# A change to a kernel

A Trainium2 kernel in Tile for eight cores. Each change is traced through the code before it is run; then its result is given, and at the end why.

## The inputs

From the reference program:

~~~python
D_MODEL = 1024
BATCH = 1
SEQ = 2048
DEPTH = 1
HEAD_DIM = 64
FOX_HEADS = 8
FOX_WIDTH = FOX_HEADS * HEAD_DIM
DIFF_HEADS = 4
DIFF_V_DIM = 2 * HEAD_DIM
DIFF_WIDTH = DIFF_HEADS * DIFF_V_DIM
DIFF_QK_WIDTH = DIFF_HEADS * 2 * HEAD_DIM
MIX_WIDTH = FOX_WIDTH + DIFF_WIDTH
D_FF = 4 * D_MODEL
Q_BLOCK = 128
RMS_EPS = 1e-6
FORGET_BIAS_INIT = 3.0
LAMBDA_INIT_STD = 0.1
IN_SPLITS = (FOX_WIDTH, FOX_WIDTH, FOX_WIDTH, FOX_HEADS, DIFF_QK_WIDTH, DIFF_QK_WIDTH, DIFF_WIDTH)
IN_COLS = sum(IN_SPLITS)
kernel_name = "hybrid_fox_diffattn_block"
_drawn_inputs = setup_float32
def setup_float32(seed: int = 0) -> dict:
    key = jax.random.key(0)
    ks = jax.random.split(key, 16)
    f32 = jnp.float32
    def gain(k, n):
        return 1.0 + 0.02 * jax.random.normal(k, (DEPTH, n), f32)
    return {
        "x": jax.random.normal(ks[0], (BATCH, SEQ, D_MODEL), f32),
        "g_pre_mix": gain(ks[1], D_MODEL),
        "w_in": jax.random.normal(ks[2], (DEPTH, D_MODEL, IN_COLS), f32) * D_MODEL ** -0.5,
        "b_forget": FORGET_BIAS_INIT + 0.1 * jax.random.normal(ks[3], (DEPTH, FOX_HEADS), f32),
        "lambda_q1": LAMBDA_INIT_STD * jax.random.normal(ks[4], (DEPTH, HEAD_DIM), f32),
        "lambda_k1": LAMBDA_INIT_STD * jax.random.normal(ks[5], (DEPTH, HEAD_DIM), f32),
        "lambda_q2": LAMBDA_INIT_STD * jax.random.normal(ks[6], (DEPTH, HEAD_DIM), f32),
        "lambda_k2": LAMBDA_INIT_STD * jax.random.normal(ks[7], (DEPTH, HEAD_DIM), f32),
        "g_subln": gain(ks[8], DIFF_V_DIM),
        "w_out": jax.random.normal(ks[9], (DEPTH, MIX_WIDTH, D_MODEL), f32) * MIX_WIDTH ** -0.5,
        "g_post_mix": gain(ks[10], D_MODEL),
        "g_pre_mlp": gain(ks[11], D_MODEL),
        "w_up": jax.random.normal(ks[12], (DEPTH, D_MODEL, D_FF), f32) * D_MODEL ** -0.5,
        "w_down": jax.random.normal(ks[13], (DEPTH, D_FF, D_MODEL), f32) * D_FF ** -0.5,
        "g_post_mlp": gain(ks[14], D_MODEL),
    }
def setup_float32(seed=0):
    import zlib
    import numpy as np
    out = dict(_drawn_inputs(seed))
    spreads = {}
    factors = {'b_forget': 23.312,
     'g_subln': 3.849,
     'g_post_mix': 10.567,
     'g_pre_mlp': 37.481,
     'g_post_mlp': 60.904}
    for name, (base, spread) in spreads.items():
        noise = np.random.default_rng([zlib.crc32(name.encode()), seed]).standard_normal(out[name].shape)
        drawn = base * np.exp(spread * noise) if base else spread * noise
        out[name] = __import__('jax').numpy.asarray(drawn.astype(out[name].dtype))
    for name, factor in factors.items():
        out[name] = (out[name] * factor).astype(out[name].dtype)
    return out
def setup_inputs():
    return {k: jnp.asarray(v).astype(jnp.bfloat16) for k, v in setup_float32(0).items()}
~~~

## The kernel

This version passes the check below.

~~~python
from contextlib import ExitStack, nullcontext
import ml_dtypes
import numpy as np
import concourse.bass as bass
from concourse import mybir
from concourse.kernels.custom_comms.operand import DstId, remote_transfer
from concourse.libnrt import (
    PhysicalAddress,
    get_dma_mask_from_physical,
    logical_to_physical_core_id,
)
ACT = mybir.ActivationFunctionType
ALU = mybir.AluOpType
AX = mybir.AxisListType
F32 = mybir.dt.float32
BF = mybir.dt.bfloat16
GROUPS = [list(range(8))]
P = 128
S = 2048
D = 1024
KD = 8
CH = 512
NCH = 4
NT = 16
FF = 4096
NF = 32
EPS = 1e-6
LAM_INIT = 0.2
AUG = 99
NORM_LIMIT = 560.0
EXCHANGE_NS = 2500
def input_shard_spec():
    return {}
def kernel(tc, ins, outs):
    nc = tc.nc
    out = outs[0]
    x = ins["x"]
    w_in, w_out, w_up, w_down = ins["w_in"], ins["w_out"], ins["w_up"], ins["w_down"]
    slopes = 4.0 ** -(np.arange(8) // 2 + 1.0)
    pos = np.arange(S)
    t_identb = nc.inline_tensor(np.eye(P).astype(ml_dtypes.bfloat16), name="c_identb")
    keep = np.where(np.arange(P)[None, :] >= np.arange(P)[:, None], 3.0e38, 0.0)
    t_pair = nc.inline_tensor(np.tile(np.eye(64), (2, 2)).astype(np.float32), name="c_pair")
    t_mask = nc.inline_tensor(keep.astype(ml_dtypes.bfloat16), name="c_mask")
    aug = np.zeros((2, 9, 35, S))
    aug[0, :, 32:] = -1.0
    aug[1, :, 0:3] = 1.0
    for row, v in ((0, pos // P * P), (1, pos % P)):
        aug[0, 0:8, row] = aug[1, 0:8, 32 + row] = -8.0 * np.outer(slopes, v)
    t_aug = nc.inline_tensor(aug.astype(ml_dtypes.bfloat16), name="c_aug")
    t_qcol = nc.inline_tensor((-8.0 * slopes[:, None, None] * (np.arange(P)[None, :, None] + P * np.arange(NT)[None, None, :]))
                              .astype(np.float32), name="c_qcol")
    t_tri = nc.inline_tensor(np.triu(np.full((P, P), 8.0)).astype(np.float32), name="c_tri")
    with ExitStack() as st:
        pp = st.enter_context(tc.sbuf_pool(name="pp", bufs=1))
        dr = st.enter_context(tc.tile_pool(name="dr", bufs=1, space=bass.MemoryType.DRAM))
        psS = st.enter_context(tc.psum_pool(name="psS", bufs=3))
        ps1 = st.enter_context(tc.psum_pool(name="ps1", bufs=1))
        def bank(tag, shape, dt=F32):
            if tag == "sc":
                return psS.tile(shape, dt, name="sc", tag="sc")
            return ps1.tile(shape, dt, name=tag, tag=tag)
        w_upt = pp.tile([P, KD, FF], BF, name="w_upt")
        w_ot = pp.tile([P, KD, D], BF, name="w_ot")
        qkx = ExitStack()
        qkp = qkx.enter_context(tc.sbuf_pool(name="qkp", bufs=1, side="right"))
        qF = qkp.tile([P, S], BF, name="qF")
        kF = qkp.tile([P, S], BF, name="kF")
        qD = qkp.tile([P, S], BF, name="qD")
        kD = qkp.tile([P, S], BF, name="kD")
        V = pp.tile([P, NT, 194], BF, name="V")
        identb = pp.tile([P, P], BF, name="identb")
        mask = pp.tile([P, P], BF, name="mask")
        onesb = pp.tile([P, P], BF, name="onesb")
        rstd = pp.tile([P, NT], F32, name="rstd")
        epst = pp.tile([P, 1], F32, name="epst")
        gpre = pp.tile([P, KD], BF, name="gpre")
        gmlp = pp.tile([P, KD], BF, name="gmlp")
        gsub = pp.tile([P, 1], BF, name="gsub")
        gs8 = pp.tile([P, 1], F32, name="gs8")
        lamv = pp.tile([P, 4, 64], BF, name="lamv")
        neglam = pp.tile([P, 1], F32, name="neglam")
        gpost = pp.tile([P, D], BF, name="gpost")
        gpm = pp.tile([P, D], BF, name="gpm")
        gpm2 = pp.tile([P, 512], BF, name="gpm2")
        pair = pp.tile([P, P], F32, name="pair")
        sendA = pp.tile([P, 8, 192], BF, name="send")
        recvA = pp.tile([P, 8, 192], BF, name="recv")
        wk = st.enter_context(tc.sbuf_pool(name="wk", bufs=1, reuse_waits="tile"))
        ppool = st.enter_context(tc.sbuf_pool(name="ppool", bufs=4, reuse_waits="tile"))
        sm = st.enter_context(tc.sbuf_pool(name="sm", bufs=3, reuse_waits="tile"))
        early = ExitStack()
        ep = early.enter_context(tc.sbuf_pool(name="ep", bufs=1))
        rp = early.enter_context(tc.sbuf_pool(name="rp", bufs=2))
        wqk = ep.tile([P, KD, 2, 2, 64], BF, name="wqk")
        wv = ep.tile([P, KD, 193], BF, name="wv")
        tri = ep.tile([P, P], F32, name="tri")
        eights = ep.tile([P, P], F32, name="eights")
        cz = ep.tile([P, NT, AUG], BF, name="cz")
        sel = ep.tile([P, 2], BF, name="sel")
        bft = ep.tile([P, 1], BF, name="bft")
        fl = ep.tile([P, NT], F32, name="fl")
        c8 = ep.tile([P, NT], F32, name="c8")
        qcol = ep.tile([P, NT], F32, name="qcol")
        nrm = ep.tile([P, NT, 4], F32, name="nrm")
        one16 = ep.tile([P, NT], F32, name="one16")
        xT = [ep.tile([P, KD, CH], BF, name=f"xT{j}") for j in range(NCH)]
        def wcol(c0, step, n, pid):
            return w_in[0, :, bass.ds(pid * step + c0, n)].rearrange("(c p) n -> p c n", p=P)
        def load_xt(j):
            nc.sync.dma_start_transpose(out=xT[j][:], in_=x[0, j * CH:(j + 1) * CH, :])
        nc.gpsimd.memset(onesb[:], 1.0)
        load_xt(0)
        nc.scalar.dma_start(out=gpre[:], in_=ins["g_pre_mix"][0].rearrange("(c p) -> p c", p=P))
        nc.scalar.preload_act_table_set("natural_log_exp_and_others")
        pid_a = nc.scalar.partition_id()
        for s in range(2):
            for side, c0 in ((0, 0), (1, 1544)):
                cols = w_in[0, :, c0:c0 + 1024].rearrange("(c p) (s n) -> s p c n", p=P, s=2)
                nc.scalar.dma_start(out=wqk[:, :, s, side, :], in_=cols[s, :, :, bass.ds(pid_a * 64, 64)])
        load_xt(1)
        load_xt(2)
        load_xt(3)
        pid_s = nc.sync.partition_id()
        pid_g = nc.gpsimd.partition_id()
        nc.gpsimd.memset(epst[:], EPS)
        nc.gpsimd.memset(V[:, :, 0:1], 1.0)
        nc.gpsimd.memset(V[:, :, 193:194], 1.0)
        nc.gpsimd.memset(sel[:], 0.0)
        nc.gpsimd.memset(sel[0:64, 0:1], 1.0)
        nc.gpsimd.memset(sel[64:128, 1:2], 1.0)
        nc.gpsimd.memset(eights[:], 8.0)
        nc.gpsimd.memset(one16[:], 1.0)
        nc.gpsimd.memset(cz[:], 0.0)
        nc.gpsimd.dma_start(out=wv[:, :, 128:192], in_=wcol(1024, 64, 64, pid_g))
        nc.gpsimd.dma_start(out=wv[:, :, 192:193], in_=wcol(1536, 1, 1, pid_g))
        nc.gpsimd.dma_start(out=wv[:, :, 0:128],
                            in_=w_in[0, :, bass.ds((pid_g // 2) * 128 + 2568, 128)].rearrange("(c p) n -> p c n", p=P))
        nc.gpsimd.dma_start(out=tri[:], in_=t_tri[:, :])
        nc.gpsimd.dma_start(out=identb[:], in_=t_identb[:, :])
        nc.gpsimd.dma_start(out=mask[:], in_=t_mask[:, :])
        nc.gpsimd.dma_start(out=bft[:], in_=ins["b_forget"][:, bass.ds(pid_g, 1)].to_broadcast([P, 1]))
        nc.gpsimd.dma_start(out=qcol[:], in_=t_qcol[bass.ds(pid_g, 1), :, :].rearrange("o p t -> (o p) t"))
        for side, tf, td in ((0, qF, qD), (1, kF, kD)):
            nc.sync.dma_start(out=tf[64:AUG, :], in_=t_aug[side, 8, :, :])
            nc.sync.dma_start(out=td[64:AUG, :], in_=t_aug[side, bass.ds(pid_s, 1), :, :].rearrange("o p t -> (o p) t"))
        nc.sync.dma_start(out=gsub[:], in_=ins["g_subln"][0].rearrange("(p o) -> p o", o=1))
        nc.sync.dma_start(out=gmlp[:], in_=ins["g_pre_mlp"][0].rearrange("(c p) -> p c", p=P))
        for i, nme in enumerate(("lambda_q1", "lambda_k1", "lambda_q2", "lambda_k2")):
            nc.sync.dma_start(out=lamv[:, i, :], in_=ins[nme][0:1, :].to_broadcast([P, 64]))
        nc.sync.dma_start(out=gpost[:], in_=ins["g_post_mix"][0:1, :].to_broadcast([P, D]))
        for n in range(2):
            nc.sync.dma_start(out=gpm2[64 * n:64 * n + 64, :], in_=ins["g_post_mlp"][0:1, n * 512:(n + 1) * 512].to_broadcast([64, 512]))
        nc.sync.dma_start(out=pair[:], in_=t_pair[:, :])
        nc.sync.dma_start(out=gpm[:], in_=ins["g_post_mlp"][0:1, :].to_broadcast([P, D]))
        for c in range(2):
            nc.sync.dma_start(out=w_ot[:, c * 4:(c + 1) * 4, :],
                              in_=w_out[0, c * 512:(c + 1) * 512, :].rearrange("(c p) n -> p c n", p=P))
        def load_up(q):
            nc.sync.dma_start(out=w_upt[:, :, q * 512:(q + 1) * 512],
                              in_=w_up[0, :, q * 512:(q + 1) * 512].rearrange("(c p) n -> p c n", p=P))
        for q in range(5):
            load_up(q)
        warm = bank("a", [P, P])
        for i in range(112):
            nc.tensor.matmul(warm[:], lhsT=onesb[:], rhs=onesb[:], start=True, stop=True, skip_group_check=True)
        def project_fox(j):
            vps = bank(f"y{j % 2}", [P, 4, 65])
            for i in range(4):
                for c in range(KD):
                    mm = nc.tensor.matmul(vps[:, i, :], lhsT=xT[j][:, c, i * P:(i + 1) * P], rhs=wv[:, c, 128:193], start=c == 0, stop=c == KD - 1)
            rb = rstd[:, 4 * j:4 * j + 4].unsqueeze(2)
            with tc.high_priority():
                nc.vector.tensor_tensor(out=fl[:, 4 * j:4 * j + 4].unsqueeze(2), in0=vps[:, :, 64:65], in1=rb, op=ALU.mult)
            nc.vector.tensor_tensor(out=V[:, 4 * j:4 * j + 4, 129:193], in0=vps[:, :, 0:64], in1=rb.to_broadcast([P, 4, 64]), op=ALU.mult)
            return mm
        def project_diff(j):
            vps = bank(("sc", "a", "y0", "y1")[j], [P, 4, P])
            for i in range(4):
                for c in range(KD):
                    nc.tensor.matmul(vps[:, i, :], lhsT=xT[j][:, c, i * P:(i + 1) * P], rhs=wv[:, c, 0:128], start=c == 0, stop=c == KD - 1)
            if j < 2:
                for i in range(4):
                    t = 4 * j + i
                    nc.scalar.activation(out=V[:, t, 1:129], in_=vps[:, i, :], func=ACT.Copy, scale=rstd[:, t:t + 1])
            else:
                rb = rstd[:, 4 * j:4 * j + 4].unsqueeze(2).to_broadcast([P, 4, P])
                nc.vector.tensor_tensor(out=V[:, 4 * j:4 * j + 4, 1:129], in0=vps[:], in1=rb, op=ALU.mult)
        Rs = {}
        sqs = {}
        def squares(j, on_act=None, on_dve=None):
            sq = wk.tile([P, KD, CH], BF, name="sq", tag="u_sb") if j % 2 else ep.tile([P, KD, CH], BF, name="sq")
            for lo, hi, eng, behind in (((0, 4, nc.scalar, None), (4, 8, nc.vector, None)),
                                        ((0, 3, nc.scalar, on_act), (3, 5, nc.vector, on_dve), (5, 8, nc.gpsimd, None)),
                                        ((0, 4, nc.scalar, on_act), (4, 8, nc.gpsimd, None)))[min(j, 2)]:
                src = xT[j][:, lo:hi, :]
                with tc.issue_after(behind.ins) if behind is not None else nullcontext():
                    if eng is nc.scalar:
                        eng.activation(out=sq[:, lo:hi, :], in_=src, func=ACT.Square)
                    else:
                        op = eng.tensor_mul(sq[:, lo:hi, :], src, src)
            if j == 3:
                tc.hold_ready_signals(GROUPS, op.ins)
            sqs[j] = sq
            return op
        sq2s = {}
        def sum_squares(j, behind=None):
            sq = sqs[j]
            (nc.gpsimd if j == 2 else nc.vector).tensor_add(sq[:, 0:4, :], sq[:, 0:4, :], sq[:, 4:8, :])
            with tc.issue_after(behind.ins) if behind is not None else nullcontext():
                nc.vector.tensor_add(sq[:, 0:2, :], sq[:, 0:2, :], sq[:, 2:4, :])
            sq2s[j] = rp.tile([P, CH], BF, name="sq2")
            nc.vector.tensor_add(sq2s[j][:], sq[:, 0, :], sq[:, 1, :])
        def row_scale(j):
            sq2 = sq2s[j]
            rps = bank("u", [P, CH])
            nc.tensor.matmul(rps[:], lhsT=onesb[:], rhs=sq2[:], start=True, stop=True)
            rlp = bank("b" if j < 2 else "u", [P, 4])
            for t in range(4):
                nc.tensor.matmul(rlp[:, t:t + 1], lhsT=sq2[:, t * P:(t + 1) * P], rhs=onesb[:, 0:1], start=True, stop=True)
            R = wk.tile([P, CH], F32, name="R", tag="A" if j % 2 else "x1", bufs=2)
            nc.scalar.activation(out=R[:], in_=rps[:], func=ACT.Ln, scale=1.0 / D, bias=epst[:])
            nc.scalar.activation(out=R[:], in_=R[:], func=ACT.Exp, scale=-0.5)
            rl = rstd[:, j * 4:(j + 1) * 4]
            nc.scalar.activation(out=rl, in_=rlp[:], func=ACT.Ln, scale=1.0 / D, bias=epst[:])
            Rs[j] = R, nc.scalar.activation(out=rl, in_=rl, func=ACT.Exp, scale=-0.5)
        def project_qk(j):
            pss = []
            for s in range(2):
                ps = bank("sc" if j < 2 else f"y{s}", [P, CH])
                for c in range(KD):
                    nc.tensor.matmul(ps[:], lhsT=wqk[:, c, s, :, :], rhs=xT[j][:, c, :], start=c == 0, stop=c == KD - 1)
                pss.append(ps)
            return pss
        def normalize_qk(j, pss):
            cs = slice(j * CH, (j + 1) * CH)
            R = Rs[j][0]
            qsqs = []
            for s, (tf, td) in enumerate(((qF, qD), (kF, kD))):
                ps = pss[s]
                nc.vector.tensor_mul(tf[0:64, cs], ps[0:64, :], R[0:64, :])
                evict = nc.vector.tensor_mul(td[0:64, cs], ps[64:128, :], R[64:128, :])
                if j < 2:
                    qsq = rp.tile([P, CH], BF, name="qsq")
                    nc.scalar.activation(out=qsq[:], in_=ps[:], func=ACT.Square)
                else:
                    qsq = ep.tile([P, CH], BF, name=f"qsq{j}{s}")
                    eng = nc.vector if j == 3 and s else nc.gpsimd
                    eng.tensor_mul(qsq[0:64, :], tf[0:64, cs], tf[0:64, cs])
                    eng.tensor_mul(qsq[64:128, :], td[0:64, cs], td[0:64, cs])
                qsqs.append(qsq)
            return qsqs, evict
        def norms(j, qsqs):
            rl = rstd[:, j * 4:(j + 1) * 4]
            nps = bank("b" if j < 2 else "u", [P, 4, 4])
            for s, qsq in enumerate(qsqs):
                for t in range(4):
                    nc.tensor.matmul(nps[:, t, 2 * s:2 * s + 2], lhsT=qsq[:, t * P:(t + 1) * P], rhs=sel[:], start=True, stop=True)
            nt = nrm[:, 4 * j:4 * j + 4, :]
            if j < 2:
                rb = rl.unsqueeze(2).to_broadcast([P, 4, 4])
                nc.vector.tensor_tensor(out=nt, in0=nps[:], in1=rb, op=ALU.mult)
                nc.vector.tensor_tensor(out=nt, in0=nt, in1=rb, op=ALU.mult)
            else:
                nc.vector.tensor_copy(nt, nps[:])
        def augment(col, qT, kT, h):
            ts, hs = slice(8 * h, 8 * h + 8), slice(1024 * h, 1024 * h + 1024)
            rem = rp.tile([P, 8], F32, name="rem")
            z = [cz[:, ts, 64 + i] for i in range(3)]
            nc.vector.tensor_copy(z[0], col[:, ts])
            nc.vector.tensor_tensor(out=rem[:], in0=col[:, ts], in1=z[0], op=ALU.subtract)
            nc.vector.tensor_copy(z[1], rem[:])
            nc.vector.tensor_tensor(out=z[2], in0=rem[:], in1=z[1], op=ALU.subtract)
            if kT is not None:
                nc.vector.tensor_copy(cz[:, ts, 96:99], cz[:, ts, 64:67])
            tp = bank("u", [P, 8, P], BF)
            for i in range(8):
                nc.tensor.transpose(tp[0:AUG, i, :], cz[:, h * 8 + i, :], identb[:])
            copied = nc.vector.tensor_copy(qT[64:67, hs], tp[64:67, :, :].rearrange("p a b -> p (a b)"))
            if kT is not None:
                nc.scalar.activation(out=kT[96:99, hs], in_=tp[96:99, :, :].rearrange("p a b -> p (a b)"), func=ACT.Copy)
            return copied
        def forget_bias(h):
            n = 8 * h + 8
            f2 = rp.tile([P, NT], F32, name="f2")
            fb = rp.tile([P, NT], F32, name="fb")
            nc.vector.tensor_scalar(out=fb[:, 0:n], in0=fl[:, 0:n], scalar1=bft[:], scalar2=None, op0=ALU.add)
            nc.scalar.activation(out=f2[:, 0:n], in_=fb[:, 0:n], func=ACT.Abs)
            nc.scalar.activation(out=f2[:, 0:n], in_=f2[:, 0:n], func=ACT.Exp, scale=-1.0)
            ln = nc.scalar.activation(out=f2[:, 0:n], in_=f2[:, 0:n], func=ACT.Ln, bias=1.0)
            nc.vector.scalar_tensor_tensor(out=fb[:, 0:n], in0=fb[:, 0:n], scalar=0.0, in1=f2[:, 0:n], op0=ALU.min, op1=ALU.subtract)
            cps = bank("u", [P, 2, NT])
            nc.tensor.matmul(cps[:, 0, 0:n], lhsT=tri[:], rhs=fb[:, 0:n], start=True, stop=True)
            nc.tensor.matmul(cps[:, 1, 0:n], lhsT=eights[:], rhs=fb[:, 0:n], start=True, stop=True)
            pre = rp.tile([P, NT + 1], F32, name="pre")
            nc.gpsimd.memset(pre[:, 0:1], 0.0)
            nc.vector.tensor_tensor_scan(out=pre[:, 1:n + 1], data0=one16[:, 0:n], data1=cps[:, 1, 0:n], initial=0.0, op0=ALU.mult, op1=ALU.add)
            nc.vector.tensor_tensor(out=c8[:, 8 * h:n], in0=cps[:, 0, 8 * h:n], in1=pre[:, 8 * h:n], op=ALU.add)
            return ln
        def guard_flag(h):
            n = 32 * h + 32
            over = rp.tile([P, NT * 4], BF, name="over")
            nc.vector.tensor_scalar(out=over[:, 0:n], in0=nrm[:].rearrange("p a b -> p (a b)")[:, 0:n], scalar1=NORM_LIMIT, scalar2=None, op0=ALU.is_gt)
            ops = bank("bu"[h], [1, NT * 4])
            nc.tensor.matmul(ops[:, 0:n], lhsT=onesb[:, 0:1], rhs=over[:, 0:n], start=True, stop=True)
            flag = rp.tile([1, 1], mybir.dt.int32, name="flag")
            nc.vector.tensor_reduce(out=flag[:], in_=ops[:, 0:n], axis=AX.X, op=ALU.max)
            return flag
        def guard(flag, h):
            unsafe = nc.values_load(flag[0:1, 0:1], min_val=0, max_val=P)
            with tc.If(unsafe > 0):
                mtp = bank("u", [P, P], BF)
                nc.tensor.transpose(mtp[:], mask[:], identb[:])
                keepT = wk.tile([P, P], F32, name="keepT", tag="C")
                nc.vector.tensor_scalar(out=keepT[:], in0=mtp[:], scalar1=-1.5e38, scalar2=None, op0=ALU.add)
                for qT, kT, base in ((qD, kD, qcol), (qF, kF, c8)):
                    m8 = rp.tile([P, NT], F32, name="m8")
                    for t in range(8 * h, 8 * h + 8):
                        parts = rp.tile([P, 8], F32, name="parts")
                        np_ = 0
                        for c in range(t // 4 + 1):
                            w = min(CH, (t + 1) * P - c * CH)
                            sc = bank("sc", [P, CH])
                            nc.tensor.matmul(sc[:, 0:w], lhsT=qT[0:AUG, t * P:(t + 1) * P], rhs=kT[0:AUG, c * CH:c * CH + w],
                                             start=True, stop=True)
                            full = w - P if c == t // 4 else w
                            if full:
                                nc.vector.tensor_reduce(out=parts[:, np_:np_ + 1], in_=sc[:, 0:full], axis=AX.X, op=ALU.max)
                                np_ += 1
                            if c == t // 4:
                                dm = wk.tile([P, P], F32, name="dm", tag="B")
                                nc.vector.tensor_tensor(out=dm[:], in0=sc[:, full:w], in1=keepT[:], op=ALU.min)
                                nc.vector.tensor_reduce(out=parts[:, np_:np_ + 1], in_=dm[:], axis=AX.X, op=ALU.max)
                                np_ += 1
                        nc.vector.tensor_reduce(out=m8[:, t:t + 1], in_=parts[:, 0:np_], axis=AX.X, op=ALU.max)
                    shifted = rp.tile([P, NT], F32, name="shifted")
                    ts = slice(8 * h, 8 * h + 8)
                    nc.vector.tensor_tensor(out=shifted[:, ts], in0=base[:, ts], in1=m8[:, ts], op=ALU.subtract)
                    augment(shifted, qT, None, h)
        squares(0)
        sum_squares(0)
        row_scale(0)
        for s in range(2):
            for c in (0, 4):
                w = wqk[:, c:c + 4, s, :, :].rearrange("p c d n -> p c (d n)")
                nc.vector.tensor_tensor(out=w, in0=w, in1=gpre[:, c:c + 4].unsqueeze(2).to_broadcast([P, 4, P]), op=ALU.mult)
        q0, evict = normalize_qk(0, project_qk(0))
        norms(0, q0)
        op = squares(1, Rs[0][1], evict)
        sum_squares(1)
        row_scale(1)
        with tc.issue_after(op.ins):
            for lo, hi in ((128, 193), (0, 128)):
                nc.gpsimd.tensor_tensor(out=wv[:, :, lo:hi], in0=wv[:, :, lo:hi],
                                        in1=gpre[:].unsqueeze(2).to_broadcast([P, KD, hi - lo]), op=ALU.mult)
        q1, _ = normalize_qk(1, project_qk(1))
        norms(1, q1)
        project_fox(0)
        mm = project_fox(1)
        with tc.high_priority():
            ln = forget_bias(0)
            copied = augment(c8, qF, kF, 0)
        flag1 = guard_flag(0)
        with tc.issue_after(mm.ins):
            project_diff(0)
            qk2 = project_qk(2)
            project_diff(1)
        squares(2, Rs[1][1])
        sum_squares(2, copied)
        squares(3, ln)
        guard(flag1, 0)
        tc.no_sync_barrier()
        def load_down(q):
            nc.sync.dma_start(out=w_dn[:, q * 4:(q + 1) * 4, :],
                              in_=w_down[0, q * 512:(q + 1) * 512, :].rearrange("(c p) n -> p c n", p=P))
        def scores(j, diff, kb):
            qT, kT = (qD, kD) if diff else (qF, kF)
            q0 = max(0, kb - 4 * j) * P
            sc = bank("sc", [P, CH])
            nc.tensor.matmul(sc[:, q0:], lhsT=kT[0:AUG, kb * P:(kb + 1) * P], rhs=qT[0:AUG, j * CH + q0:(j + 1) * CH],
                             start=True, stop=True)
            pt = ppool.tile([P, CH], BF, name="pt")
            nc.scalar.activation(out=pt[:, q0:], in_=sc[:, q0:], func=ACT.Exp, scale=0.125)
            if kb >= 4 * j:
                nc.vector.tensor_tensor(out=pt[:, q0:q0 + P], in0=pt[:, q0:q0 + P], in1=mask[:], op=ALU.min)
            return pt
        def pv(j, diff, kb, pt, dst, opens):
            for qb in range(max(0, kb - 4 * j), 4):
                vv = V[:, kb, 0:129] if diff else V[:, kb, 129:194]
                nc.tensor.matmul(dst(qb), lhsT=pt[:, qb * P:(qb + 1) * P], rhs=vv, start=kb == 0 and opens(qb),
                                 stop=kb == 4 * j + qb, skip_group_check=True)
        def put(send, b0, n, diff, acc):
            rec = sm.tile([P, n, 1], F32, name=f"rec{n}")
            den, num = (acc[:, :, 0:1], acc[:, :, 1:129]) if diff else (acc[:, :, 64:65], acc[:, :, 0:64])
            w = 128 if diff else 64
            nc.vector.reciprocal(out=rec[:], in_=den)
            nc.vector.tensor_tensor(out=send[:, b0:b0 + n, 64:192] if diff else send[:, b0:b0 + n, 0:64], in0=num,
                                    in1=rec[:].to_broadcast([P, n, w]), op=ALU.mult)
        def attend_both(j, send, beside=None, steps=()):
            b0 = (j % 2) * 4
            acc = [bank(t, [P, 388]) for t in "ab"]
            dif = [a[:, 0:258].rearrange("p (q c) -> p q c", c=129) for a in acc]
            fox = [a[:, 258:388].rearrange("p (q c) -> p q c", c=65) for a in acc]
            for kb in range(4 * j + 4):
                pd = scores(j, True, kb)
                pf = scores(j, False, kb)
                pv(j, True, kb, pd, lambda qb: dif[qb // 2][:, qb % 2, :], lambda qb: qb % 2 == 0)
                pv(j, False, kb, pf, lambda qb: fox[qb // 2][:, qb % 2, :], lambda qb: False)
                if kb in steps:
                    next(beside, None)
            for h in range(2):
                put(send, b0 + 2 * h, 2, True, dif[h])
                put(send, b0 + 2 * h, 2, False, fox[h])
        def peer(arm, r):
            return logical_to_physical_core_id(arm.logical - arm.logical % 8 + r, arm.node_id_4, trn_type="TRN2")
        def all_to_all(recv, send, expected_ns):
            with tc.collective(replica_groups=GROUPS, shared_outs=[recv[:]], sems=1) as cc:
                for arm in tc.SwitchCoreId([mybir.EngineType.Pool], n=512):
                    rank, taken, transfers = arm.logical % 8, 0, {}
                    masks = {d: get_dma_mask_from_physical(arm.pa.phys, peer(arm, d)) for d in range(8)}
                    for d in sorted(masks, key=lambda d: bin(masks[d]).count("1")):
                        mine = [e for e in range(16) if (masks[d] & ~taken) >> e & 1][:2]
                        assert len(mine) == 2
                        engines = sum(1 << e for e in mine)
                        taken |= engines
                        pa = PhysicalAddress.from_phys(peer(arm, d), node_id=arm.node_id_4)
                        transfers[d] = remote_transfer(dst_ids=[DstId(rid=pa.rid, pnc=pa.pnc)], dma_engine_mask=engines,
                                                       remote_sem=cc.sems[0].sem, src=send[:, d, :], dst=recv[:, rank, :])
                    cc.remote_dma_fused([transfers[d] for d in range(8)])
                cc.wait_inc(cc.sems[0], 16, acquire=[recv[:]], expected_ns=expected_ns)
        def rstd_of(ss, n, w):
            r = sm.tile([P, w], F32, name=f"rst{w}")
            nc.scalar.activation(out=r[:], in_=ss, func=ACT.Ln, scale=1.0 / n, bias=epst[:])
            nc.scalar.activation(out=r[:], in_=r[:], func=ACT.Exp, scale=-0.5)
            return r
        def rstd_pair(ss):
            part = sm.tile([P, 1], F32, name="part")
            nc.vector.tensor_scalar(out=part[:], in0=ss[:, 0:1], scalar1=1.0 / D, scalar2=EPS, op0=ALU.mult, op1=ALU.add)
            r = sm.tile([P, 1], F32, name="rst1")
            nc.scalar.activation(out=r[:], in_=ss[:, 1:2], func=ACT.Ln, scale=1.0 / D, bias=part[:])
            nc.scalar.activation(out=r[:], in_=r[:], func=ACT.Exp, scale=-0.5)
            return r
        def load_rows(h):
            xr = wk.tile([P, D], BF, name="xr", tag="xr")
            nc.sync.dma_start(out=xr[:], in_=x[0, bass.ds(pid_s * P + h * 1024, P), :])
            return xr
        def sumsq(halves, w=512):
            ss = sm.tile([P, 2], F32, name="ss")
            for n, ap in enumerate(halves):
                junk = wk.tile([P, w], BF, name="junk", tag="C")
                nc.scalar.activation(out=junk[:], in_=ap, func=ACT.Square, accum_out=ss[:, n:n + 1])
            return rstd_pair(ss)
        def outproj(h, recv, xr, yb, res):
            o = wk.tile([P, 4, 128], F32, name="o", tag="A", bufs=2)
            rv = recv[:].rearrange("p (h n) c -> p h n c", n=2)
            nc.vector.scalar_tensor_tensor(out=o[:], in0=rv[:, :, 1, 64:192], scalar=neglam[:], in1=rv[:, :, 0, 64:192],
                                           op0=ALU.mult, op1=ALU.add)
            osq = wk.tile([P, 4, 128], F32, name="osq", tag="C")
            nc.vector.tensor_mul(osq[:], o[:], o[:])
            ss4 = sm.tile([P, 4], F32, name="ss4")
            nc.vector.tensor_reduce(out=ss4[:], in_=osq[:], axis=AX.X, op=ALU.add)
            r4 = rstd_of(ss4[:], 128, 4)
            mixr = wk.tile([P, D], BF, name="mixr", tag="A", bufs=2)
            nc.gpsimd.tensor_copy(mixr[:, 0:512].rearrange("p (h c) -> p h c", h=8), recv[:, :, 0:64])
            nc.vector.tensor_tensor(out=mixr[:, 512:1024].rearrange("p (h c) -> p h c", h=4), in0=o[:],
                                    in1=r4[:].unsqueeze(2).to_broadcast([P, 4, 128]), op=ALU.mult)
            tps = bank("u", [P, KD, P], BF)
            for c in range(KD):
                nc.tensor.transpose(tps[:, c, :], mixr[:, c * P:(c + 1) * P], identb[:])
            mixT = wk.tile([P, KD, P], BF, name="mixT", tag="B")
            nc.vector.tensor_copy(mixT[:, 0:4, :], tps[:, 0:4, :])
            nc.vector.tensor_scalar(out=mixT[:, 4:8, :], in0=tps[:, 4:8, :], scalar1=gs8[:], scalar2=None, op0=ALU.mult)
            mps = [bank(yb[n], [P, 512]) for n in range(2)]
            for n in range(2):
                for c in range(KD):
                    if c % 2 == 0:
                        yield
                    nc.tensor.matmul(mps[n][:], lhsT=mixT[:, c, :], rhs=w_ot[:, c, n * 512:(n + 1) * 512],
                                     start=c == 0, stop=c == KD - 1)
            yield
            r1 = sumsq([m[:] for m in mps])
            x1 = wk.tile([P, D], BF, name="x1", bufs=2)
            for n in range(2):
                yield
                hs = slice(n * 512, (n + 1) * 512)
                nc.vector.scalar_tensor_tensor(out=x1[:, hs], in0=mps[n][:], scalar=r1[:], in1=gpost[:, hs], op0=ALU.mult, op1=ALU.mult)
            nc.vector.tensor_add(x1[:], x1[:], xr[:])
            yield
            r2 = sumsq([x1[:, 0:512], x1[:, 512:1024]])
            yield
            x1b = wk.tile([P, D], BF, name="x1b", tag="A", bufs=2)
            nc.vector.tensor_scalar(out=x1b[:], in0=x1[:], scalar1=r2[:], scalar2=None, op0=ALU.mult)
            tps2 = bank("u", [P, KD, P], BF)
            for c in range(KD):
                nc.tensor.transpose(tps2[:, c, :], x1b[:, c * P:(c + 1) * P], identb[:])
            yield
            hT = wk.tile([P, KD, P], BF, name="hT", tag="B")
            nc.vector.tensor_tensor(out=hT[:], in0=tps2[:], in1=gmlp[:].unsqueeze(2).to_broadcast([P, KD, P]), op=ALU.mult)
            res.extend((x1, hT))
        def up(hT, tags, on_dve):
            u = wk.tile([P, NF, P], BF, name="u_sb")
            for g in range(NF // 4):
                ups = bank(tags[g % len(tags)], [P, 4, P])
                for fi in range(4):
                    f = g * 4 + fi
                    for c in range(KD):
                        nc.tensor.matmul(ups[:, fi, :], lhsT=w_upt[:, c, f * P:(f + 1) * P], rhs=hT[:, c, :],
                                         start=c == 0, stop=c == KD - 1)
                rl = wk.tile([P, 4, P], BF, name="rl", bufs=2)
                if on_dve:
                    nc.vector.tensor_scalar(out=rl[:], in0=ups[:], scalar1=0.0, scalar2=None, op0=ALU.max)
                else:
                    nc.scalar.activation(out=rl[:], in_=ups[:], func=ACT.Relu)
                nc.vector.tensor_mul(u[:, g * 4:(g + 1) * 4, :], rl[:], rl[:])
            return u
        def down(u, yb):
            yps = [bank(yb[n], [P, 512]) for n in range(2)]
            for n in range(2):
                for f in range(NF):
                    nc.tensor.matmul(yps[n][:], lhsT=u[:, f, :], rhs=w_dn[:, f, n * 512:(n + 1) * 512],
                                     start=f == 0, stop=f == NF - 1)
            return yps
        def final(yps, x1):
            yo = wk.tile([P, 2, 512], BF, name="yo", tag="A", bufs=2)
            yg = wk.tile([P, 2, 512], BF, name="yg", tag="A", bufs=2)
            ss = sm.tile([P, 2], F32, name="ss")
            for n in range(2):
                hs = slice(n * 512, (n + 1) * 512)
                junk = wk.tile([P, 512], BF, name="junk", tag="C")
                nc.scalar.activation(out=junk[:], in_=yps[n][:], func=ACT.Square, accum_out=ss[:, n:n + 1])
                nc.vector.tensor_tensor(out=yg[:, n, :], in0=yps[n][:], in1=gpm[:, hs], op=ALU.mult)
            r3 = rstd_pair(ss)
            for n in range(2):
                hs = slice(n * 512, (n + 1) * 512)
                nc.vector.scalar_tensor_tensor(out=yo[:, n, :], in0=yg[:, n, :], scalar=r3[:], in1=x1[:, hs], op0=ALU.mult, op1=ALU.add)
            gather([yo[:, n, :] for n in range(2)], lambda n: nc.sync.dma_start(
                out=out[0, 0:1024, n * 512:(n + 1) * 512].rearrange("(r p) d -> p r d", p=P), in_=ev[:, n, :, :]))
        def gather(pieces, store):
            with tc.collective(replica_groups=GROUPS, shared_outs=[ev[:]], sems=2, alternate_barrier_sems=True) as cc:
                for arm in tc.SwitchCoreId([mybir.EngineType.Pool], n=512):
                    rank, dst = arm.logical % 8, peer(arm, 0)
                    pa = PhysicalAddress.from_phys(dst, node_id=arm.node_id_4)
                    for i, piece in enumerate(pieces):
                        cc.remote_dma(ev[:, i, rank, :], piece, remote_sem=cc.sems[i], pid=pa.pnc, routing_id=pa.rid,
                                      dma_engine_mask=get_dma_mask_from_physical(arm.pa.phys, dst))
                    if rank == 0:
                        inc = sum(bin(get_dma_mask_from_physical(peer(arm, r), dst)).count("1") for r in range(8))
                        for i in range(2):
                            cc.wait_inc(cc.sems[i], inc, acquire=[ev[:, i, :, :]], expected_ns=EXCHANGE_NS)
            for i in range(2):
                store(i)
        def down_by_rows(u, x1):
            xs = wk.tile([P, 2, 512], BF, name="xs", tag="xr")
            for i in range(2):
                for n in range(2):
                    nc.sync.dma_start(out=xs[64 * n:64 * n + 64, i, :], in_=x1[64 * i:64 * i + 64, n * 512:(n + 1) * 512])
            yo = wk.tile([P, 2, 512], BF, name="yo", tag="A", bufs=2)
            yg = wk.tile([P, 2, 512], BF, name="yg", tag="A", bufs=2)
            for i in range(2):
                yp = bank("ab"[i], [P, 512])
                for f in range(NF):
                    for n in range(2):
                        nc.tensor.matmul(yp[64 * n:64 * n + 64, :], lhsT=u[:, f, 64 * i:64 * i + 64], rhs=w_dn[:, f, n * 512:(n + 1) * 512],
                                         start=f == 0, stop=f == NF - 1, skip_group_check=True)
                ss = sm.tile([P, 1], F32, name="ssr")
                junk = wk.tile([P, 512], BF, name="junk", tag="C")
                nc.scalar.activation(out=junk[:], in_=yp[:], func=ACT.Square, accum_out=ss[:])
                nc.vector.tensor_tensor(out=yg[:, i, :], in0=yp[:], in1=gpm2[:], op=ALU.mult)
                tot = bank("u", [P, 1])
                nc.tensor.matmul(tot[:], lhsT=pair[:], rhs=ss[:], start=True, stop=True)
                r3 = rstd_of(tot[:], D, 1)
                nc.vector.scalar_tensor_tensor(out=yo[:, i, :], in0=yg[:, i, :], scalar=r3[:], in1=xs[:, i, :], op0=ALU.mult, op1=ALU.add)
            def store(i):
                rows = out[0, 1024:2048, :].rearrange("(r h p) (n d) -> h n p r d", h=2, p=64, n=2)
                for n in range(2):
                    (nc.sync, nc.scalar)[n].dma_start(out=rows[i, n], in_=ev[64 * n:64 * n + 64, i, :, :])
            gather([yo[:, i, :] for i in range(2)], store)
        row_scale(2)
        attend_both(0, sendA)
        q2, _ = normalize_qk(2, qk2)
        sum_squares(3)
        row_scale(3)
        project_fox(2)
        project_fox(3)
        with tc.high_priority():
            forget_bias(1)
            augment(c8, qF, kF, 1)
        attend_both(1, sendA)
        q3, _ = normalize_qk(3, project_qk(3))
        norms(2, q2)
        norms(3, q3)
        flag2 = guard_flag(1)
        project_diff(2)
        project_diff(3)
        nc.vector.tensor_scalar(out=gs8[:], in0=gsub[:], scalar1=1.0 - LAM_INIT, scalar2=None, op0=ALU.mult)
        lpr = wk.tile([P, 2, 64], F32, name="lpr", tag="C")
        lsum = sm.tile([P, 2], F32, name="lsum")
        nc.vector.tensor_mul(lpr[:, 0, :], lamv[:, 0, :], lamv[:, 1, :])
        nc.vector.tensor_mul(lpr[:, 1, :], lamv[:, 2, :], lamv[:, 3, :])
        nc.vector.tensor_reduce(out=lsum[:], in_=lpr[:], axis=AX.X, op=ALU.add)
        nc.scalar.activation(out=lsum[:], in_=lsum[:], func=ACT.Exp)
        nc.vector.tensor_scalar(out=neglam[:], in0=lsum[:, 1:2], scalar1=lsum[:, 0:1], scalar2=-LAM_INIT, op0=ALU.subtract, op1=ALU.add)
        xrA = load_rows(0)
        all_to_all(recvA, sendA, 5000)
        guard(flag2, 1)
        tc.no_sync_barrier()
        early.close()
        lp = st.enter_context(tc.sbuf_pool(name="lp", bufs=1, reuse_waits="tile"))
        w_dn = lp.tile([P, NF, D], BF, name="w_dn")
        nc.gpsimd.tensor_copy(w_upt[:, 0, 2560::512], recvA[:, 0, 0:3])
        nc.gpsimd.tensor_copy(w_dn[:, ::4, 0:1], recvA[:, :, 0:1])
        for q in range(5, 8):
            load_up(q)
        for q in range(NF // 4):
            load_down(q)
        sendB = pp.tile([P, 8, 192], BF, name="send")
        rowsA, rowsB = [], []
        stepsA = outproj(0, recvA, xrA, ("y0", "y1"), rowsA)
        next(stepsA)
        attend_both(2, sendB, stepsA, range(2, 10))
        recvB = pp.tile([P, 8, 192], BF, name="recv")
        attend_both(3, sendB, stepsA, range(1, 12))
        xrB = load_rows(1)
        x1A, hTA = rowsA
        qkx.close()
        evp = st.enter_context(tc.sbuf_pool(name="evp", bufs=1, side="right", reuse_waits="tile"))
        ev = evp.tile([P, 2, 8, 512], BF, name="ev")
        all_to_all(recvB, sendB, EXCHANGE_NS)
        uA = up(hTA, ("u", "y0", "y1"), True)
        for _ in outproj(1, recvB, xrB, ("a", "b"), rowsB):
            pass
        x1B, hTB = rowsB
        yA = down(uA, ("y0", "y1"))
        for r in range(8):
            for n in range(2):
                nc.gpsimd.memset(ev[:, n, r, :], 0.0)
        final(yA, x1A)
        uB = up(hTB, ("u", "sc", "sc"), False)
        down_by_rows(uB, x1B)
~~~

## The check

Each version is built for the chip and then run in the instruction-level simulator with its race detector on. The run must end, and the outputs must be finite and agree with the reference within bounds. A version can fail by a data race, a semaphore race, a deadlock, NaN or inf, wrong values, a read of memory that it has not written, or a refusal by the build. The simulator fills memory that was never written with NaN and refuses most reads of bytes that still belong to an earlier tile. Tile gives a tile its slot at its first write; tiles of one tag take their slots in the order in which the code first writes them, while other ready work may be reordered; a deadlock over slots is found when the kernel is built. The race detector takes semaphore waits and drains, with what follows from them, as order. Queue order serves between TensorE's matmuls and transposes, except in the row-tile case below; on another engine it does not order a compute instruction's write after an earlier compute instruction's read, whatever the distance. It also counts as data races, when nothing orders them, two engines on one PSUM bank and 32-partition quadrant, reads included; two matmuls from different row tiles of one tiling mode into one bank and quadrant; and two Pool instructions in which different Q7 cores both read or both write the same 16 partitions, the cores being counted from each operand's start partition. A wait on an engine's compute instruction covers its earlier compute instructions. Most reads of SBUF or PSUM bytes last written under another tensor's name are refused, padding included.

## Change 1, to the kernel above

~~~diff
--- before.py
+++ after.py
@@ -175,7 +175,7 @@
             nc.vector.tensor_tensor(out=V[:, 4 * j:4 * j + 4, 129:193], in0=vps[:, :, 0:64], in1=rb.to_broadcast([P, 4, 64]), op=ALU.mult)
             return mm
         def project_diff(j):
-            vps = bank(("sc", "a", "y0", "y1")[j], [P, 4, P])
+            vps = bank(("sc", "a", "y1", "y1")[j], [P, 4, P])
             for i in range(4):
                 for c in range(KD):
                     nc.tensor.matmul(vps[:, i, :], lhsT=xT[j][:, c, i * P:(i + 1) * P], rhs=wv[:, c, 0:128], start=c == 0, stop=c == KD - 1)
@@ -183,9 +183,10 @@
                 for i in range(4):
                     t = 4 * j + i
                     nc.scalar.activation(out=V[:, t, 1:129], in_=vps[:, i, :], func=ACT.Copy, scale=rstd[:, t:t + 1])
-            else:
-                rb = rstd[:, 4 * j:4 * j + 4].unsqueeze(2).to_broadcast([P, 4, P])
-                nc.vector.tensor_tensor(out=V[:, 4 * j:4 * j + 4, 1:129], in0=vps[:], in1=rb, op=ALU.mult)
+            return vps
+        def scale_diff(j, vps):
+            rb = rstd[:, 4 * j:4 * j + 4].unsqueeze(2).to_broadcast([P, 4, P])
+            nc.vector.tensor_tensor(out=V[:, 4 * j:4 * j + 4, 1:129], in0=vps[:], in1=rb, op=ALU.mult)
         Rs = {}
         sqs = {}
         def squares(j, on_act=None, on_dve=None):
@@ -224,9 +225,9 @@
             rl = rstd[:, j * 4:(j + 1) * 4]
             nc.scalar.activation(out=rl, in_=rlp[:], func=ACT.Ln, scale=1.0 / D, bias=epst[:])
             Rs[j] = R, nc.scalar.activation(out=rl, in_=rl, func=ACT.Exp, scale=-0.5)
-        def project_qk(j):
+        def project_qk(j, sides=(0, 1)):
             pss = []
-            for s in range(2):
+            for s in sides:
                 ps = bank("sc" if j < 2 else f"y{s}", [P, CH])
                 for c in range(KD):
                     nc.tensor.matmul(ps[:], lhsT=wqk[:, c, s, :, :], rhs=xT[j][:, c, :], start=c == 0, stop=c == KD - 1)
@@ -363,8 +364,9 @@
         flag1 = guard_flag(0)
         with tc.issue_after(mm.ins):
             project_diff(0)
-            qk2 = project_qk(2)
+            qk2 = project_qk(2, (0,))
             project_diff(1)
+            diff2 = project_diff(2)
         squares(2, Rs[1][1])
         sum_squares(2, copied)
         squares(3, ln)
@@ -450,6 +452,12 @@
                 junk = wk.tile([P, w], BF, name="junk", tag="C")
                 nc.scalar.activation(out=junk[:], in_=ap, func=ACT.Square, accum_out=ss[:, n:n + 1])
             return rstd_pair(ss)
+        def sumsq_rows(x1):
+            sq = wk.tile([P, D], BF, name="x1sq", tag="C")
+            nc.vector.tensor_mul(sq[:], x1[:], x1[:])
+            ss = sm.tile([P, 1], F32, name="ssr")
+            nc.vector.tensor_reduce(out=ss[:], in_=sq[:], axis=AX.X, op=ALU.add)
+            return rstd_of(ss[:], D, 1)
         def outproj(h, recv, xr, yb, res):
             o = wk.tile([P, 4, 128], F32, name="o", tag="A", bufs=2)
             rv = recv[:].rearrange("p (h n) c -> p h n c", n=2)
@@ -486,7 +494,7 @@
                 nc.vector.scalar_tensor_tensor(out=x1[:, hs], in0=mps[n][:], scalar=r1[:], in1=gpost[:, hs], op0=ALU.mult, op1=ALU.mult)
             nc.vector.tensor_add(x1[:], x1[:], xr[:])
             yield
-            r2 = sumsq([x1[:, 0:512], x1[:, 512:1024]])
+            r2 = sumsq_rows(x1) if h == 0 else sumsq([x1[:, 0:512], x1[:, 512:1024]])
             yield
             x1b = wk.tile([P, D], BF, name="x1b", tag="A", bufs=2)
             nc.vector.tensor_scalar(out=x1b[:], in0=x1[:], scalar1=r2[:], scalar2=None, op0=ALU.mult)
@@ -575,9 +583,12 @@
                 for n in range(2):
                     (nc.sync, nc.scalar)[n].dma_start(out=rows[i, n], in_=ev[64 * n:64 * n + 64, i, :, :])
             gather([yo[:, i, :] for i in range(2)], store)
-        row_scale(2)
-        attend_both(0, sendA)
-        q2, _ = normalize_qk(2, qk2)
+        def scale2():
+            row_scale(2)
+            scale_diff(2, diff2)
+            yield
+        attend_both(0, sendA, scale2(), (0,))
+        q2, _ = normalize_qk(2, qk2 + project_qk(2, (1,)))
         sum_squares(3)
         row_scale(3)
         project_fox(2)
@@ -590,8 +601,7 @@
         norms(2, q2)
         norms(3, q3)
         flag2 = guard_flag(1)
-        project_diff(2)
-        project_diff(3)
+        scale_diff(3, project_diff(3))
         nc.vector.tensor_scalar(out=gs8[:], in0=gsub[:], scalar1=1.0 - LAM_INIT, scalar2=None, op0=ALU.mult)
         lpr = wk.tile([P, 2, 64], F32, name="lpr", tag="C")
         lsum = sm.tile([P, 2], F32, name="lsum")
~~~

### Trace

1. Diff, in order.
 - `project_diff` bank list: j=2 moves from "y0" to "y1"; j=3 stays "y1".
 - The j>=2 eviction moves to a new `scale_diff(j, vps)` on VectorE, writing V[:, 4j:4j+4, 1:129] from PSUM and `rstd`; `project_diff` now returns `vps`.
 - `project_qk` gains `sides`.
 - Early block: `qk2` is only side 0 (y0), and `diff2 = project_diff(2)` (y1) is added.
 - New `sumsq_rows`: x1sq [P,1024] bf16 in wk tag "C", ssr in sm, then `rstd_of`; used for r2 when h == 0.
 - `scale2` generator runs `row_scale(2)` and `scale_diff(2, diff2)` inside `attend_both(0)` at kb 0; side 1 of project_qk(2) follows attend_both(0).
 - `project_diff(2)` leaves the late place; `scale_diff(3, project_diff(3))` remains.

2. Bank count. PSUM has 8 banks: "sc" takes 3, and a, b, u, y0, y1 take one each. `diff2` is [P,4,128] fp32, 2048 bytes, exactly one bank. No tag is added.

3. Order of tenants on y1. First writes: fox(1), diff2, qk2 side 1, fox(3), qk3 side 1, diff3, then mps[1] of outproj(0). On y0: fox(0), qk2 side 0, fox(2), qk3 side 0, mps[0]. Can any tenant need something that only a later tenant supplies?
 - fox(1) is released by its two VectorE reads (`fl` and V), which need rstd of j=1 from row_scale(1), already written.
 - diff2 is released by `scale_diff(2, diff2)`. That needs rstd[:, 8:12], from row_scale(2), which needs sq2s[2] and bank u. Neither comes from y1.
 - qk2 side 1 then needs the freed y1, xT[2] and wqk; it is released by normalize_qk(2), which reads `Rs[2][0]`, already produced.
 The chain points backward at each link, so no slot cycle shows.

4. Does bank u close in row_scale(2)? It takes u for `rps`, then u again for `rlp` since j is 2. `rps` is read only by the first Ln into R, which goes to tag "x1" with bufs=2 (R0 in one slot, R2 in the other). The Ln waits on nothing from rlp. After it, rlp is written and read by its own Ln. The u tenants in `guard(flag1, 0)` are traced before this point and end inside the If.

5. First trip of attend_both(0): kb=0 gives pd and pf, their scores in two "sc" slots, then the pv matmuls into a and b. After them `if kb in steps` with steps (0,) runs `next(beside, None)`, so row_scale(2) and scale_diff(2) are traced completely before the `yield`. kb=1, 2 and 3 are not in steps, and the generator stays suspended with nothing after the yield. So `Rs[2]` exists when normalize_qk(2) is called. Bank a was project_diff(1)'s, released by four ScalarE copies that need only rstd[:, 4:8], and those precede it.

6. Is wv ready for the early diff2? Columns 0:128 are multiplied by gpre on GpSimd before `project_fox(0)`; project_diff(0) and (1) in the same block read these very columns. xT[2] was loaded by its own transposing DMA on the sync queue, and qk2 side 0 just before reads it whole. Tile supplies the waits for both.

7. `qk2 + project_qk(2, (1,))`: each call returns a list of one, so the sum has length 2, side 0 then side 1, as `pss[s]` expects. Side 1 uses f"y{s}" = "y1". wqk and xT[2] live in `ep`, closed only by `early.close()` much later. xT[2] is never rewritten.

8. V writes. scale_diff(2) writes blocks 8 to 11, columns 1:129, while attend_both(0) reads blocks 0 to 3 and attend_both(1) blocks 0 to 7. Blocks 8 and up are first read in attend_both(2). Columns 0 and 193 come from the memsets; 129:193 of blocks 8:12 come from project_fox(2). scale_diff(3) gives blocks 12 to 15. Coverage is complete, and each j is still scaled exactly once.

9. Accumulation bits in y1. The four groups i=0..3 of diff2 run one after another, each ending at c=7 before the next `start`. The Trainium skill's PSUM page says first_mm clears bits over the bank, not data, so finished groups keep their sums. VectorE alone reads y1 here, behind Tile's wait on the TensorE writes; the next y1 writer, qk2 side 1, is held by the slot release. Thus no two engines meet on that bank.

10. Does diff2 surviving the guard and `no_sync_barrier` matter? The If body takes only "u" and "sc" in PSUM. y1 is untouched there, just as qk2's second half previously sat in y1 across the same stretch.

11. sumsq_rows. x1sq takes 1024 × 2 = 2048 bytes; tag "C" already holds osq at 4 × 128 × 4 = 2048 bytes, so the slot does not grow. Order on C in outproj(0): osq, two junks for r1, x1sq, then later users. osq is dead after ss4; the junks are never read. x1sq is fully written by tensor_mul before tensor_reduce reads it. Both inputs are x1 at partition 0, so the quadrants match.

12. ssr is [P,1] fp32 in sm, with the shape and name that down_by_rows uses, so no new tag. tensor_reduce has fp32 output; the squares round to bf16, relative error about 2^-9 each, averaging out over 1024 terms. `rstd_of(ss[:], D, 1)` gives (sum/D + eps)^-0.5, the quantity rstd_pair computed. Its tile is rst1 [P,1] with bufs=3; r1 is consumed before r2, so no pile-up arises. r2 feeds tensor_scalar as an fp32 [P,1] scalar.

13. Generator pacing of outproj(0): the yields around r2 are unchanged, so `rowsA` is still filled within the two `attend_both` calls: the initial next, 8 trips from range(2,10), 11 from range(1,12). The yields number 8 in the matmul loops, 1 before r1, 2 in the x1 loop, then 4 more up to hT: 15. The 20 nexts exceed that, and hT is written on the sixteenth.

14. ScalarE loses two Square reads in h=0 and their junk tiles; no wait that another access relied on goes with them, because Tile derives waits from the remaining accesses. `part` and `ss` simply rotate less.

15. Weighing: the riskiest new access is diff2 holding y1 from before the guard until kb 0 of attend_both(0). It is closed by `scale_diff(2, diff2)` being traced in scale2 ahead of `project_qk(2, (1,))`, with its rstd input coming through bank u alone. No fault was found in the other places. The forecast is a pass.

Verdict before the run: it passes the check (chance of passing: 90 in 100).

### Result

The version passed the check.

## Why change 1 passed

A near version deadlocked:

~~~text
concourse.bass_interp.DeadlockException: Deadlock detected!
Tile sc_716 (needed by I-709, BassTileConditionalBlock from kernel.py::312) is waiting for a slot of tag 'sc' (without tag= or offset=, a tile's tag is its name) of pool 'psS' (bufs=3); only 1 of that tag's slots is held (by sc_650), but this control-flow block can't start until as many are free as its body uses.
If the tiles on a line above must be live at the same time, raise bufs= for their tag or give some of them another tag.
Core 0, ins I-898, InstTileBarrier from kernel.py::374 deadlocked waiting for instruction I-709, BassTileConditionalBlock from kernel.py::312 to start in instruction I-898
[cut]
~~~

From that version to this one:

~~~diff
--- before.py
+++ after.py
@@ -176,5 +176,5 @@
             return mm
         def project_diff(j):
-            vps = bank(("sc", "a", "sc", "y1")[j], [P, 4, P])
+            vps = bank(("sc", "a", "y1", "y1")[j], [P, 4, P])
             for i in range(4):
                 for c in range(KD):
@@ -226,7 +226,7 @@
             nc.scalar.activation(out=rl, in_=rlp[:], func=ACT.Ln, scale=1.0 / D, bias=epst[:])
             Rs[j] = R, nc.scalar.activation(out=rl, in_=rl, func=ACT.Exp, scale=-0.5)
-        def project_qk(j):
+        def project_qk(j, sides=(0, 1)):
             pss = []
-            for s in range(2):
+            for s in sides:
                 ps = bank("sc" if j < 2 else f"y{s}", [P, CH])
                 for c in range(KD):
@@ -365,5 +365,5 @@
         with tc.issue_after(mm.ins):
             project_diff(0)
-            qk2 = project_qk(2)
+            qk2 = project_qk(2, (0,))
             project_diff(1)
             diff2 = project_diff(2)
@@ -589,5 +589,5 @@
             yield
         attend_both(0, sendA, scale2(), (0,))
-        q2, _ = normalize_qk(2, qk2)
+        q2, _ = normalize_qk(2, qk2 + project_qk(2, (1,)))
         sum_squares(3)
         row_scale(3)
~~~

The place that could most easily have broken is `diff2`. It is written before `guard(flag1, 0)` and `tc.no_sync_barrier()`, but freed only by `scale_diff(2, diff2)`, which `scale2` traces after both.

The rule comes from the near version's message: the conditional block cannot start until as many slots are free as its body uses. In PSUM the body of `guard` takes tags "u" and "sc" (`sc = bank("sc", [P, CH])`), and "sc" has three slots.

The near version placed `diff2` in "sc". The message shows `sc_650` holding one slot, and the two that are left do not suffice for I-709, which needs `sc_716`. `sc_650` is `diff2`: every other "sc" tile written before `guard(flag1, 0)` is also read before it. Barrier I-898 waits for I-709. The read that frees `diff2` is traced behind that barrier, so the wait closes into a cycle.

Here `("sc", "a", "y1", "y1")[j]` keeps `diff2` in "y1", which the body never uses. That tag has one slot, so side 1 of `project_qk(2)` had to leave it. `project_qk(2, (0,))` takes only "y0" early, and `project_qk(2, (1,))` comes after `attend_both(0, sendA, scale2(), (0,))`, where `diff2` has been read. The bank move and the split therefore belong together; either alone is not run. The simulator pass does not settle a chip run.

The trace in hindsight. The forecast was right. Step 10 decided it: the If body takes "only "u" and "sc" in PSUM", so a tile in "y1" can live across it. Step 3 supplied the other half, ordering `diff2` before side 1 of `project_qk(2)` in that single slot.

Step 13 is false in "4 more up to hT: 15" and "on the sixteenth". After the two yields of the x1 loop three remain: after the add, after r2 and after the second transposes. The yields are 8 + 1 + 2 + 3 = 14, and `hT` is written on the fifteenth `next`, still inside the 20.

The run settles the doubts about the slot chain and the bf16 squares in `sumsq_rows`, for this check only.

To carry over. When a PSUM tile is made to live across an If block and barrier, check that its tag still has as many slots free as the block's body uses, and, where the tag has a single slot, that no later tenant is first written before the barrier or needed by the read that frees the tile.
